# A change to a kernel

A Trainium2 kernel in Tile. Each change is traced through the code before it is run; then its result is given, and at the end why.

## The inputs

From the reference program:

~~~python
D_MODEL = 1024
BATCH = 1
SEQ = 512
DEPTH = 2
N_MIXERS = 2
N_SSD_LAYERS = (DEPTH + N_MIXERS - 1) // N_MIXERS
N_LRU_LAYERS = DEPTH // N_MIXERS
SSD_EXPAND = 2
SSD_D_INNER = SSD_EXPAND * D_MODEL
SSD_HEADDIM = 64
SSD_HEADS = SSD_D_INNER // SSD_HEADDIM
SSD_GROUPS = 4
SSD_HPG = SSD_HEADS // SSD_GROUPS
SSD_D_STATE = 128
SSD_CONV = 4
SSD_CHUNK = 128
SSD_CONV_DIM = SSD_D_INNER + 2 * SSD_GROUPS * SSD_D_STATE
SSD_IN_DIM = SSD_D_INNER + SSD_CONV_DIM + SSD_HEADS
LRU_WIDTH = 1280
LRU_HEADS = 10
LRU_BLOCK = LRU_WIDTH // LRU_HEADS
LRU_CONV = 4
LRU_C = 8.0
D_FF = 4 * D_MODEL
FFN_CONV = 3
EPS = 1e-6
N_EVEN = (DEPTH + 1) // 2
N_ODD = DEPTH // 2
HGRN_DIM = D_MODEL // 2
HGRN_HEAD_DIM = 128
HGRN_HEADS = HGRN_DIM // HGRN_HEAD_DIM
HGRN_CHUNK = 64
S5_DIM = D_MODEL - HGRN_DIM
S5_GROUP = 16
S5_GROUPS = S5_DIM // S5_GROUP
S5_STATE = 64
S5_DT_MIN = 1e-3
S5_DT_MAX = 1e-1
EVEN_IN = 4 * HGRN_DIM + S5_DIM
MLA_HEADS = 8
MLA_Q_RANK = 384
MLA_KV_RANK = 256
def setup_inputs(seed=0):
    out = dict(first_inputs(seed))
    for name, value in second_inputs(seed + 1).items():
        if name != "x":
            out[name + "_2"] = value
    return out
def setup_inputs(seed=0):
    import zlib
    import numpy as np
    out = dict(_drawn_inputs(seed))
    spreads = {}
    factors = {'ssd_conv_b': 3.292,
     'lru_b_gx': 8.0,
     'lru_b_ga': 8.0,
     'lru_b_out': 3.267,
     'ffn_conv_b': 3.815,
     'norm_mix_g_2': 6.161,
     'norm_ffn_g_2': 5.36,
     'final_norm_g_2': 8.309,
     'hgrn_lb_logits_2': 3.295,
     'hgrn_norm_g_2': 8.0,
     's5_a_re_2': 64.0,
     's5_a_im_2': 64.0,
     's5_log_dt_2': 64.0,
     's5_b_re_2': 64.0,
     's5_b_im_2': 64.0,
     's5_c_re_2': 64.0,
     's5_c_im_2': 64.0,
     's5_b_glu_2': 46.584,
     'mla_q_norm_g_2': 8.0,
     'mla_kv_norm_g_2': 8.0,
     'ffn_conv_b_2': 7.817}
    for name, (base, spread) in spreads.items():
        noise = np.random.default_rng([zlib.crc32(name.encode()), seed]).standard_normal(out[name].shape)
        drawn = base * np.exp(spread * noise) if base else spread * noise
        out[name] = __import__('jax').numpy.asarray(drawn.astype(out[name].dtype))
    for name, factor in factors.items():
        out[name] = (out[name] * factor).astype(out[name].dtype)
    return out
~~~

## The kernel

This version passes the check below. Parts that the changes do not touch are left out, as marked.

~~~python
import numpy as np
import concourse.bass as bass
import concourse.tile as tile
from concourse import mybir
from concourse.masks import make_identity
F32 = mybir.dt.float32
F32R = mybir.dt.float32r
I32 = mybir.dt.int32
AF = mybir.ActivationFunctionType
ALU = mybir.AluOpType
AX = mybir.AxisListType
PSUM = bass.MemoryType.PSUM
DRAM = bass.MemoryType.DRAM
P = 128
T = 512
KD = 8
# ... lines 17 to 26 left out
def _chunks(w, order, per):
    b = _blocks(w)
    ks = np.array([k for k, _ in order])
    js = np.array([j for _, j in order])
    g = b[ks, js]
    n = len(order) // per
# ... lines 33 to 60 left out
def layout(i):
    out, v = {}, Vec()
    def bc(a):
# ... lines 64 to 79 left out
    v.add("dtb", bc(i["ssd_dt_bias"][0]))
    v.add("alog", bc(i["ssd_a_log"][0]))
# ... lines 82 to 95 left out
    out["xT"] = np.ascontiguousarray(i["x"][0].T.reshape(KD, P, T).transpose(1, 0, 2))
# ... lines 97 to 110 left out
def weights(i, used):
# ... lines 112 to 127 left out
    bc = _by_channel(512)
    w = i["even_w_in_2"][0]
    w = np.concatenate([w[:, :2048], w[:, 2048 + bc]], 1)
    kj = [(k, j) for j in range(16, 20) for k in range(KD)]
    kj += [(k, j) for k in range(KD) for j in range(8, 12)]
    for h in range(4):
        kj += [(k, j) for j in (4 + h, h, 12 + h) for k in range(KD)]
    wo = i["even_w_out_2"][0]
    wo = np.concatenate([wo[:512], wo[512 + bc]], 0)
    parts.update(ein=_chunks(w, kj, 8), glu=_down(i["s5_w_glu_2"][0][bc][:, bc], _groups(4)),
# ... lines 138 to 163 left out
        self.pool, self.allocs = pool, allocs
    def tile(self, shape, dt, name, tag=None, bufs=None):
        kw = {k: v for k, v in (("tag", tag), ("bufs", bufs)) if v is not None}
        t = self.pool.tile(shape, dt, name=name, **kw)
        if tag is not None:
            self.allocs.setdefault((id(self), tag), []).append(t.tensor.name)
        return t
class Chunk:
    def __init__(self, halves):
        self.halves = halves
    def blk(self, n):
        hi, lo = self.halves[n // 4]
        s = slice((n % 4) * P, (n % 4) * P + P)
        return hi[:, s], lo[:, s]
class Weights:
    def __init__(self, c, ap):
        self.c, self.ap, self.n = c, ap, ap.shape[0]
        self.used, self.count, self.halves, self.raw = [], {}, [], None
        self.look, self.plan, self.done = 2, ("av",), 0
    def load(self):
        c, i = self.c, self.done // 2
        m = min(2, self.n - i)
        self.raw = c.wraw.tile([P, 2, 1024], F32, name="raw", tag="raw")
        if i:
            c.nc.sync.dma_start(self.raw[:, :m], self.ap[i:i + m].rearrange("j p f -> p j f"))
    def load_half(self, h):
        s = slice((h % 2) * T, (h % 2) * T + T)
        self.c.nc.sync.dma_start(self.raw[:, h // 2, s], self.ap[h // 2][:, s])
    def _half(self):
        c, h = self.c, self.done
        i = h // 2
        if h % 4 == 0 and h:
            self.load()
        r = self.raw[:, i % 2, (h % 2) * T:(h % 2) * T + T]
        hi = c.wsp.tile([P, T], F32R, name="wh", tag="wh")
        lo = c.wsp.tile([P, T], F32R, name="wl", tag="wl")
        e = self.plan[h % len(self.plan)]
        if e[0] == "a":
            c.nc.scalar.copy(hi, r)
        else:
            c.nc.vector.tensor_copy(hi, r)
        (c.nc.gpsimd if e[1] == "g" else c.nc.vector).tensor_tensor(lo, r, hi.bitcast(F32), op=ALU.subtract)
        self.halves.append((hi, lo))
        self.done += 1
    def ahead(self, n):
        while self.done < min(n, 2 * self.n):
            self._half()
    def next(self, name):
        i = len(self.used)
        self.used.append((name, self.count.get(name, 0)))
        self.count[name] = self.count.get(name, 0) + 1
        self.ahead(2 * i + 2 + self.look)
        return Chunk(self.halves[2 * i:2 * i + 2])
class Flow:
    def __init__(self):
        self.t, self.q, self.n = 0.0, [], 0
    def spawn(self, gen, prio, delay=0.0, cond=None):
        self.q.append([prio, self.n, gen, self.t + delay, cond])
        self.n += 1
# ... lines 223 to 238 left out
def build(tc, nc, aps, at, stages):
# ... lines 240 to 243 left out
    with ExitStack() as st:
# ... lines 245 to 249 left out
        main = pool("main")
# ... lines 251 to 256 left out
        V, A, G, PE = nc.vector, nc.scalar, nc.gpsimd, nc.tensor
        W = Weights(c, aps["w"])
        nv = aps["vec"].shape[1]
        vec = const.tile([P, nv], F32, name="vec")
        x = [main.tile([P, T], F32, name=f"x{k}") for k in range(KD)]
        A.preload_act_table_set("exp_and_others")
        nc.scalar.dma_start(vec[:, :16], aps["vec"][:, :16])
        W.load()
        for k in range(KD):
            nc.sync.dma_start(x[k], aps["xT"][:, k])
            if k in (0, 3):
                W.load_half(k // 3)
        for h in (2, 3):
            W.load_half(h)
        nc.sync.dma_start(vec[:, 16:], aps["vec"][:, 16:])
        def vc(name, j=0, n=1):
            o, m = at[name]
            assert j + n <= m
            return vec[:, o + j:o + j + n]
        ones = const.tile([P, P], F32, name="ones")
        G.memset(ones, 1.0)
        ident = const.tile([P, P], F32, name="ident")
        make_identity(nc, ident)
        epsb = const.tile([P, 1], F32, name="epsb")
        G.memset(epsb, EPS)
        eps4 = const.tile([P, 1], F32, name="eps4")
        G.memset(eps4, 4 * EPS)
        FINE = True
        HALF = (slice(0, 256), slice(256, 512))
        FULL = slice(0, T)
        def tmp(name, w=T, dt=F32):
            return wk.tile([P, w], dt, name=name, tag="t")
        def mmps(tag="mm"):
            if tag == "mm":
                return mmpool.tile([P, T], F32, name=tag, tag=tag)
            return c.ps.tile([P, T], F32, name=tag, tag=tag, bufs=c.psb[tag])
        def tt(o, a, b, op=ALU.mult, eng=None):
            (eng or V).tensor_tensor(o, a, b, op=op)
        def mm3(ps, w, xx, first, last):
            (wh, wl), (xh, xl) = w, xx
            PE.matmul(ps, lhsT=wh, rhs=xh, start=first, stop=False)
            PE.matmul(ps, lhsT=wh, rhs=xl, start=False, stop=False)
            PE.matmul(ps, lhsT=wl, rhs=xh, start=False, stop=last)
        def cut(xx, sl):
            return xx[0][:, sl], xx[1][:, sl]
        def proj(ps, ch, xs, k0=0):
            n = len(xs)
            for k in range(n):
                mm3(ps, ch.blk(k0 + k), xs[k], k == 0, k == n - 1)
        def split_to(hi, lo, src, eng=None):
            A.copy(hi, src)
            tt(lo, src, hi.bitcast(F32), ALU.subtract, eng=eng)
            return hi, lo
        def split(pl, src, name, bufs=1, eng=None):
            return split_to(pl.tile([P, T], F32R, name=name + "h", tag=name + "h", bufs=bufs),
                            pl.tile([P, T], F32R, name=name + "l", tag=name + "l", bufs=bufs), src, eng)
        def split_in(src, k):
            return split_to(main.tile([P, T], F32R, name=f"xh{k}", tag=f"xh{k}"),
                            main.tile([P, T], F32R, name=f"xl{k}", tag=f"xl{k}"), src)
        def add_square(s, t, k, sl=FULL, eng=None):
            if k == 0:
                A.activation(s[:, sl], t[:, sl], AF.Square)
            else:
                q = tmp("sq")
                A.activation(q[:, sl], t[:, sl], AF.Square)
                tt(s[:, sl], s[:, sl], q[:, sl], ALU.add, eng=eng)
        def log_exp():
            tc.keep_in_program_order(A.preload_act_table_set("natural_log_exp_and_others"))
        def inv_rms(r, s, n, sl=FULL, eps=None, load=True, fine=False):
            if load:
                log_exp()
            ps = mmps("ax")
            PE.matmul(ps[:, sl], lhsT=ones, rhs=s[:, sl], start=True, stop=True)
            A.activation(r[:, sl], ps[:, sl], AF.Ln, scale=1.0 / n, bias=epsb if eps is None else eps)
            A.activation(r[:, sl], r[:, sl], AF.Exp, scale=-0.5)
            if fine:
                m = tmp("m")
                A.activation(m[:, sl], ps[:, sl], AF.Identity, scale=1.0 / n, bias=epsb if eps is None else eps)
                V.scalar_tensor_tensor(m[:, sl], m[:, sl], -0.5, r[:, sl], op0=ALU.mult, op1=ALU.mult)
                tt(m[:, sl], m[:, sl], r[:, sl])
                V.scalar_tensor_tensor(r[:, sl], m[:, sl], 1.5, r[:, sl], op0=ALU.add, op1=ALU.mult)
        def new_s():
            return rpool.tile([P, T], F32, name="S", tag="S")
        def new_r():
            return rpool.tile([P, T], F32, name="R", tag="R")
        def rstd(tiles, n, eps=None, eng=None, r=None):
            s, r = new_s(), new_r() if r is None else r
            for k, t in enumerate(tiles):
                add_square(s, t, k, eng=eng)
            inv_rms(r, s, n, eps=eps, fine=FINE)
            return r
        class Entry:
            def __init__(self, gain):
                self.gain, self.xs, self.s, self.r = gain, [None] * KD, new_s(), None
                self.squared = False
            def put(self, k, sl=FULL, square=True):
                gk = vc(self.gain, k)
                if self.xs[k] is None:
                    self.xs[k] = (main.tile([P, T], F32R, name=f"xh{k}", tag=f"xh{k}"),
                                  main.tile([P, T], F32R, name=f"xl{k}", tag=f"xl{k}"))
                hi, lo = self.xs[k]
                self.last = A.activation(hi[:, sl], x[k][:, sl], AF.Identity, scale=gk)
                V.scalar_tensor_tensor(lo[:, sl], x[k][:, sl], gk, hi[:, sl].bitcast(F32),
                                       op0=ALU.mult, op1=ALU.subtract)
                if square:
                    add_square(self.s, x[k], k, sl, eng=G)
                    self.squared = True
            def norm(self, load=True):
                if self.r is None:
                    if not self.squared:
                        with tc.issue_after(self.last.ins):
                            for k in range(KD):
                                add_square(self.s, x[k], k)
                    self.r = new_r()
                    inv_rms(self.r, self.s, KD * P, load=load, fine=FINE)
                return self.r
        def down(name, hs, acc, first=None):
            n = len(hs)
            per = 8 // n
            for j in range(KD):
                if j % per == 0:
                    ch = W.next(name)
                ps = mmps(c.dn)
                proj(ps, ch, hs, k0=(j % per) * n)
                if first is None:
                    tt(acc[j], ps, acc[j], ALU.add)
                else:
                    first(acc[j], ps, j)
                yield n * 0.65, 0.0
        def copy_first(a, ps, j):
            A.copy(a, ps)
        def drain(gen):
            for _ in gen:
                pass
        def post_end(name, hs, acc, gpost, nxt, units, xo=None):
            n = len(hs)
            per = 8 // n
            W.look = 0
            log_exp()
            c.dn = "dn" if "dn" in c.psb else "ax"
            chs = [W.next(name) for _ in range(n)]
            s, r = new_s(), new_r()
            def dn(j, h):
                sl = HALF[h]
                ps = mmps(c.dn)
                for k in range(n):
                    mm3(ps[:, sl], chs[j // per].blk((j % per) * n + k), cut(hs[k], sl), k == 0, k == n - 1)
                tt(acc[j][:, sl], ps[:, sl], acc[j][:, sl], ALU.add)
                add_square(s, acc[j], j, sl)
            def newx(k, h):
                sl = HALF[h]
                t = tmp("nx")
                tt(t[:, sl], acc[k][:, sl], r[:, sl], eng=G)
                V.scalar_tensor_tensor(x[k][:, sl], t[:, sl], vc(gpost, k), (xo or x)[k][:, sl],
                                       op0=ALU.mult, op1=ALU.add)
                nxt.put(k, sl)
            for j in range(KD):
                dn(j, 0)
            for j in range(3):
                dn(j, 1)
            inv_rms(r, s, KD * P, HALF[0], load=False)
            for j in range(3, KD):
                dn(j, 1)
            for k in range(KD):
                newx(k, 0)
            uc = [W.next(u) for u in units]
            up = [mmps() for _ in units]
            for k in range(KD):
                for u, ps in zip(uc, up):
                    mm3(ps[:, HALF[0]], u.blk(k), cut(nxt.xs[k], HALF[0]), k == 0, k == KD - 1)
                if k == 1:
                    inv_rms(r, s, KD * P, HALF[1], load=False)
            for k in range(KD):
                newx(k, 1)
            for u, ps in zip(uc, up):
                for k in range(KD):
                    mm3(ps[:, HALF[1]], u.blk(k), cut(nxt.xs[k], HALF[1]), k == 0, k == KD - 1)
            W.look = 2
            return up
        def res_end(name, hs, nxt):
            n = len(hs)
            per = 8 // n
            for j in range(KD):
                if j % per == 0:
                    ch = W.next(name)
# ... lines 442 to 444 left out
                nxt.put(j)
            return []
        def final_end(name, hs):
            n = len(hs)
            per = 8 // n
            W.look = 0
            log_exp()
            c.dn = "dn" if "dn" in c.psb else "ax"
            chs = [W.next(name) for _ in range(n)]
            s, r = new_s(), new_r()
            def dn(j, h):
                sl = HALF[h]
                ps = mmps(c.dn)
                for k in range(n):
                    mm3(ps[:, sl], chs[j // per].blk((j % per) * n + k), cut(hs[k], sl), k == 0, k == n - 1)
                tt(x[j][:, sl], ps[:, sl], x[j][:, sl], ALU.add)
                add_square(s, x[j], j, sl)
            def outs(h):
                sl = HALF[h]
                for k in range(0, KD, 2):
                    o = tmp("o").rearrange("p (j t) -> p j t", j=2)
                    for j in range(2):
                        V.scalar_tensor_tensor(o[:, j], x[k + j][:, sl], vc("final", k + j), r[:, sl],
                                               op0=ALU.mult, op1=ALU.mult)
                    nc.sync.dma_start(aps["out"][:, k:k + 2, sl], o)
            for j in range(KD):
# ... lines 471 to 473 left out
            inv_rms(r, s, KD * P, HALF[0], load=False)
            for j in range(3, KD):
                dn(j, 1)
            outs(0)
            inv_rms(r, s, KD * P, HALF[1], load=False)
# ... lines 479 to 516 left out
        def ssd(pl, ent, pre, fin):
            NT = 24
            acc = x
            xs = ent.xs
            kept = dram.tile([P, KD, T], F32, name="kept")
            warm_up()
            U = pl.tile([P, P], F32, name="U")
            G.affine_select(U, ones, pattern=[[1, P]], base=0, channel_multiplier=-1,
                            compare_op=ALU.is_ge, fill=0.0)
            Lf = pl.tile([P, P], F32, name="Lf")
            G.affine_select(Lf, ones, pattern=[[-1, P]], base=0, channel_multiplier=1,
                            compare_op=ALU.is_gt, fill=0.0)
            L = pl.tile([P, P], F32R, name="L")
            V.tensor_copy(L, Lf)
            cwh = pl.tile([P, 5 * NT], F32, name="cwh")
            V.tensor_scalar(cwh, vc("scw", 0, 5 * NT), 0.5, None, op0=ALU.mult)
            def sm(name, dt=F32, w=P):
                return pl.tile([P, w], dt, name=name)
            dt, da, dtdec, etot = sm("dt"), sm("da"), sm("dtdec"), sm("etot")
            dah, dal = sm("dah", F32R), sm("dal", F32R)
            ecsh = pl.tile([32, T], F32R, name="ecsh")
            ecsl = pl.tile([32, T], F32R, name="ecsl")
            flow = Flow()
# ... lines 540 to 545 stand in the diff
                    PE.transpose(pt[:, q * 32:q * 32 + 32], dtT[:, q * P:q * P + P], ident[:32, :32])
                v = tmp("dtv", P)
                tt(v.rearrange("p (q h) -> p q h", q=4), pt[:, :P].rearrange("p (q h) -> p q h", q=4),
                   vc("dtb", 0, 32).unsqueeze(1).to_broadcast([P, 4, 32]), ALU.add)
                softplus(dt, v, P)
                ea = tmp("ea", 32)
                A.activation(ea, vc("alog", 0, 32), AF.Exp)
                V.scalar_tensor_tensor(da.rearrange("p (q h) -> p q h", q=4),
                                       dt.rearrange("p (q h) -> p q h", q=4), -1.0,
                                       ea.unsqueeze(1).to_broadcast([P, 4, 32]), op0=ALU.mult, op1=ALU.mult)
                V.tensor_copy(dah, da)
                tt(dal, da, dah.bitcast(F32), ALU.subtract)
                yield 0.5, 8.0
                pd = mmps("ax")
                PE.matmul(pd[:, :P], lhsT=Lf, rhs=da, start=True, stop=True)
                PE.matmul(pd[:, P:2 * P], lhsT=ones, rhs=da, start=True, stop=True)
                dec = tmp("dec", P)
                A.activation(dec, pd[:, :P], AF.Exp)
                tt(dtdec, dt, dec)
                A.activation(etot, pd[:, P:2 * P], AF.Exp)
                pc = mmps("ax")
                for q in range(4):
                    PE.matmul(pc[:32, q * P:q * P + P], lhsT=da[:, q * 32:q * 32 + 32], rhs=U,
                              start=True, stop=True)
                ecs = tmp("ecs")
                A.activation(ecs[:32], pc[:32], AF.Exp)
                A.copy(ecsh, ecs[:32])
                tt(ecsl, ecs[:32], ecsh.bitcast(F32), ALU.subtract)
                yield 1.3, 0.0
            def pad_in(ps):
                pad = padded("cp", 4)
                tt(pad[:, 3:], ps, R[0])
                return pad
            def conv_silu(pad, ch, name, bufs):
                w = [cwh[:, t * NT + ch:t * NT + ch + 1] for t in range(5)]
                o = conv("co", pad, 4, w[:4], w[4])
                th = tmp("th")
                A.activation(th, o, AF.Tanh)
                y = pl.tile([P, T], F32, name=name, tag=name, bufs=bufs)
                V.scalar_tensor_tensor(y, th, 1.0, o, op0=ALU.add, op1=ALU.mult)
                return y
            def b3(a, n, m):
                return a.unsqueeze(2).to_broadcast([P, n, m])
            def bcs(g, B, C, out):
                pb = mmps("ax")
                for q in range(4):
                    PE.transpose(pb[:, q * P:q * P + P], B[:, q * P:q * P + P], ident)
# ... lines 593 to 607 left out
            def core(g, qd, bc, xc, zs, gated):
                Bt, cbm, C, selr = bc
                xdt = pl.tile([P, 4, 256], F32, name="xdt", tag="xdt", bufs=2)
                xdd = tmp("xdd"), tmp("xdd")
                for q2 in range(2):
                    px = mmps("ax")
                    for q in range(2):
                        for j in range(2):
                            PE.transpose(px[:, (2 * q + j) * P:(2 * q + j) * P + P],
                                         xc[j][:, (2 * q2 + q) * P:(2 * q2 + q) * P + P], ident)
                    p4 = px.rearrange("p (q h e) -> p q h e", q=2, h=4)
                    def hd(a):
                        a = a.rearrange("p (q h) -> p q h", q=4)[:, 2 * q2:2 * q2 + 2]
                        return a[:, :, 8 * g + 4 * qd:8 * g + 4 * qd + 4].unsqueeze(3).to_broadcast([P, 2, 4, 64])
# ... lines 622 to 624 left out
                def seg(q):
                    h0 = q * 32 + 8 * g + 4 * qd
                    pg = mmps("ax")
                    for n, d in enumerate((dah, dal)):
                        u = tmp("ud", dt=F32R)
                        tt(u.rearrange("p (h l) -> p h l", h=4), U.unsqueeze(1).to_broadcast([P, 4, P]),
                           b3(d.bitcast(F32)[:, h0:h0 + 4], 4, P), eng=G)
# ... lines 632 to 641 left out
                for q in range(3):
# ... lines 643 to 649 left out
                    else:
                        hs_ = slice(q * 32 + 8 * g + 4 * qd, q * 32 + 8 * g + 4 * qd + 4)
# ... lines 652 to 666 left out
                for jj in range(2):
                    j = 2 * qd + jj
# ... lines 669 to 680 left out
                    V.scalar_tensor_tensor(y, xc[jj], vc("sd", ch), py[jj], op0=ALU.mult, op1=ALU.add)
                    tt(y[:, P:], y[:, P:], be[:, P:], ALU.add)
                    tt(zs[jj], y, zs[jj])
                    if j == 0:
                        sums[g] = new_s()
                    add_square(sums[g], zs[jj], j)
                    gated.append(zs[jj])
                    yield 1.0, 0.0
                st_.quads += 1
                if qd == 0:
# ... lines 691 to 693 left out
                inv_rms(rg, sums[g], 4 * P, eps=eps4)
                yield 0.9, 4.0, lambda: st_.downs >= g
                hs = []
                for j in range(4):
                    n = tmp("yn")
                    V.scalar_tensor_tensor(n, gated[j], vc("snorm", 4 * g + j), rg, op0=ALU.mult, op1=ALU.mult)
                    hs.append(split(pl, n, "hs", bufs=4, eng=G if g < 3 else None))
                st_.normed += 1
                yield 0.9, 0.0
                if g < 3:
                    def dn():
                        for n, d in enumerate(down("sout", hs, acc, copy_first if g == 0 else None)):
                            yield d + ((lambda: st_.quads == 8) if g == 2 and n == 2 else None,)
                        st_.downs += 1
                    flow.spawn(dn(), 5, 6.0)
                else:
                    drain(down("sout", hs[:2], acc))
                    st_.hs = hs[2:]
            def unit(tag="mm"):
                ps = mmps(tag)
                proj(ps, W.next("sin"), xs)
                return ps
            def dense():
                pd = unit()
                pre = [unit(), unit()]
                R[0] = ent.norm()
# ... lines 720 to 728 stand in the diff
                    return pad_in(unit()), 5.2
                for k in range(KD):
                    nc.sync.dma_start(kept[:, k], x[k])
                for g in range(4):
                    ps, d = one()
                    B = conv_silu(ps, 16 + g, "B", 1)
                    yield d, 0.0
                    ps, d = one()
                    C = conv_silu(ps, 20 + g, "C", 2)
                    bc, gated = [], []
                    flow.spawn(bcs(g, B, C, bc), 0, 9.0)
                    yield d, 0.0
                    for qd in range(2):
                        n = 2 * g + qd
                        yield 0.0, 0.0, lambda: st_.quads >= n - 1 and st_.normed >= g - 1 + qd
                        xc, zs = [], []
                        for j in range(2):
                            ps, d = one()
                            xc.append(conv_silu(ps, 4 * g + 2 * qd + j, "xc", 5))
                            yield d, 0.0
                        for j in range(2):
                            ps, d = unit(), 5.2
                            z = tmp("z")
                            tt(z, ps, R[0])
                            th = tmp("th")
                            A.activation(th, z, AF.Tanh, scale=0.5)
                            zt = pl.tile([P, T], F32, name="zs", tag="zs", bufs=7)
                            V.scalar_tensor_tensor(zt, th, 1.0, z, op0=ALU.add, op1=ALU.mult)
                            zs.append(zt)
                            yield d, 0.0
                        flow.spawn(core(g, qd, bc, xc, zs, gated), 0, 4.0)
            flow.spawn(dense(), 3)
            flow.run()
            xo = []
            for k in range(KD):
                t = pl.tile([P, T], F32, name="xo", tag="zs" if k < 7 else "xc", bufs=7 if k < 7 else 5)
                nc.scalar.dma_start(t, kept[:, k])
                xo.append(t)
            return fin("sout", st_.hs, acc, "norm_mix_post0", xo)
        def lru(pl, ent, pre, fin):
            acc = [pl.tile([P, T], F32, name=f"acc{j}") for j in range(KD)]
            NH = 10
            xs = ent.xs
            flow = Flow()
            pre = list(pre)
            def more(n):
                for _ in range(n):
                    ps = mmps("ax")
                    proj(ps, W.next("lin"), xs)
                    pre.append(ps)
# ... lines 779 to 795 left out
            hseq, held, done = {}, [None], [0]
            def unit():
                if pre:
                    return pre.pop(0)
                ps = mmps()
                proj(ps, W.next("lin"), xs)
                return ps
            def gates(pair, xb, xbs):
                hold = []
                for h in pair:
                    if h % 4 == 0:
                        held[0] = W.next("lg")
# ... lines 808 to 824 left out
                for n, h in enumerate(pair):
                    A.activation(ths[n], ths[n], AF.Sqrt, scale=0.25)
                    V.scalar_tensor_tensor(ths[n], ats[n], 1.0, ths[n], op0=ALU.add, op1=ALU.mult)
                    tt(gx[n], gx[n], ths[n], eng=G)
# ... lines 829 to 831 left out
                done[0] += 1
                yield 2.6, 0.0
            def dense():
                for p in range(0, NH, 2):
                    xb, xbs = {}, {}
                    yield 0.0, 0.0, lambda: done[0] >= p // 2 - 1
# ... lines 838 to 845 left out
                    flow.spawn(gates((p, p + 1), xb, xbs), 0, 9.0)
                prev = None
                for q, grp in enumerate((range(4), range(4, 8), range(8, 10))):
# ... lines 849 to 857 left out
                    if prev is not None:
                        yield from down("lout", prev, acc, bias_first if q == 1 else None)
# ... lines 860 to 863 left out
            flow.spawn(dense(), 3)
            flow.run()
            return fin("lout", held[0], acc, "norm_mix_post1")
# ... lines 867 to 890 left out
        def s5_tables(pl):
# ... lines 892 to 923 left out
            def cmul(orr, oi, xr, xi, yr, yi, u, w, eng=None):
                tt(u, xr, yr, eng=eng)
                tt(w, xi, yi, eng=eng)
                tt(orr, u, w, ALU.subtract, eng=eng)
                tt(u, xr, yi, eng=eng)
                tt(w, xi, yr, eng=eng)
                tt(oi, u, w, ALU.add, eng=eng)
# ... lines 931 to 975 left out
            for m in range(4):
# ... lines 977 to 981 left out
                bc = tmp("bc")
                nc.scalar.dma_start(bc, aps["s5bc"][m])
                B, B2, C, C2 = (bc[:, n * P:n * P + P] for n in range(4))
                bb, bb2, u = (big(n, P) for n in ("bb", "bb2", "bu"))
                tt(v3(bb), v3(B), b3(cre, 16))
                tt(v3(u), v3(B2), b3(cim, 16))
                tt(bb, bb, u, ALU.add)
# ... lines 989 to 994 left out
                G.tensor_copy(bbp[:, :, :16], v3(bb))
# ... lines 996 to 1006 left out
                tt(r4(H, 8), pw4(rvr, 8), f4(bb, 8), eng=G)
                tt(r4(W_, 8), pw4(rvi, 8), f4(bb2, 8), eng=G)
                tt(H[:, :1024], H[:, :1024], W_[:, :1024], ALU.add, eng=G)
# ... lines 1010 to 1021 left out
                tt(r4(D, 9), pw4(pwr, 9), f4(C, 9), eng=G)
                tt(r4(W_, 9), pw4(pwi, 9), f4(C2, 9), eng=G)
                tt(D, D, W_, ALU.subtract, eng=G)
# ... lines 1025 to 1048 left out
                for k in range(6):
# ... lines 1050 to 1053 left out
                    cmul(c3[:, :, n:2 * n], s3[:, :, n:2 * n], c3[:, :, :n], s3[:, :, :n], cn, sn, a_, b_, eng=G)
# ... lines 1055 to 1061 left out
        def even(pl, ent, pre, fin):
            def sm(name, w):
                return pl.tile([P, w], F32, name=name)
            pre, xs = list(pre), ent.xs
            while len(pre) < 4:
                ps = mmps("mm" if len(pre) < 3 else "ax")
                proj(ps, W.next("ein"), xs)
                pre.append(ps)
            r = ent.norm()
            flow = Flow()
# ... lines 1072 to 1100 left out
            def unit():
                if pre:
                    return pre.pop(0)
                ps = mmps()
                proj(ps, W.next("ein"), xs)
                return ps
            vt = [pl.tile([P, T], F32, name=f"v{q}") for q in range(4)]
            def dense():
                for m in range(4):
# ... lines 1110 to 1115 left out
                    flow.spawn(s5(m), 1, 8.0)
                pv = [mmps("mm" if q < 3 else "ax") for q in range(4)]
                for kk in range(4):
                    ch = W.next("ein")
                    for k2 in range(2):
                        k = 2 * kk + k2
                        wh, wl = ch.halves[k2]
                        for q in range(4):
# ... lines 1124 to 1126 left out
                            PE.matmul(pv[q], lhsT=xh, rhs=wl, start=False, stop=k == KD - 1)
# ... lines 1128 to 1133 left out
                for h in range(4):
# ... lines 1135 to 1145 left out
                    flow.spawn(head(h, *t), 0, 3.0)
# ... lines 1147 to 1168 left out
            def head(h, f, q, g):
# ... lines 1170 to 1198 left out
                for n in range(1, 7):
                    V.scalar_tensor_tensor(st[:, n], st[:, n - 1], eb[:, 64 * n + 63:64 * n + 64], ds[n],
                                           op0=ALU.mult, op1=ALU.add)
                yield 1.5, 5.0
                po = mmps("ax")
                for blk in range(4):
                    s = slice(blk * P, blk * P + P)
                    PE.matmul(po[:, s], lhsT=vt[blk][:, h * P:h * P + P], rhs=at_[:, s], start=True, stop=False)
                    for n in (2 * blk, 2 * blk + 1):
                        if n:
                            s = slice(n * 64, n * 64 + 64)
                            PE.matmul(po[:, s], lhsT=st[:, n - 1], rhs=q[:, s], start=False, stop=n % 2 == 1)
                o = tmp("o")
                A.copy(o, po)
                s = tmp("so")
                add_square(s, o, 0)
                yield 2.4, 4.0
                rr = tmp("ro")
                inv_rms(rr, s, P, load=False)
                V.scalar_tensor_tensor(o, o, hng[:, h:h + 1], rr, op0=ALU.mult, op1=ALU.mult)
                tt(o, o, g)
                hs[h] = split(pl, o, "hs", bufs=4)
                live[0] -= 1
                if h == 1:
                    flow.spawn(down("eout", hs[:2], x), 6, 4.0, lambda: sent[0] == 4)
                yield 0.9, 0.0
            def s5(m):
                yield 0.0, 0.0, lambda: ph[0] >= m and ph[2] >= m - 1
                W1 = pl.tile([P, 1024], F32, name="sE", tag="sE", bufs=1)
                nc.sync.dma_start(W1, s5t[m][:, :1024])
                up = pl.tile([P, 8, 64], F32, name="up", tag="up", bufs=2)
                nc.sync.dma_start(up, ud[m])
                yield 0.0, 4.0, lambda: ph[1] >= m
                W2 = pl.tile([P, 1536], F32, name="sR", tag="sR", bufs=1)
                nc.sync.dma_start(W2, s5t[m][:, 3072:])
                tc_, ts_, rho = (W2[:, n * T:n * T + T] for n in range(3))
                pX = mmps("ax")
# ... lines 1236 to 1252 left out
                tt(X, X, tc_, eng=G)
# ... lines 1254 to 1260 left out
                tt(Sc, Sc, tc_, eng=G)
# ... lines 1262 to 1285 left out
                if all(t is not None for t in z):
                    flow.spawn(glu(), 4, 5.0, lambda: ready[0])
            def glu():
                for m in range(4):
                    A.activation(z[m], z[m], AF.Gelu_apprx_tanh)
                zs = [split_in(z[k], k) for k in range(4)]
                for j in range(4):
                    if j % 2 == 0:
                        ch = W.next("glu")
                    ps = mmps()
                    proj(ps, ch, zs, k0=4 * (j % 2))
# ... lines 1297 to 1305 left out
                flow.spawn(dn(), 5, 3.0)
            flow.spawn(dense(), 3)
            flow.run()
            return fin("eout", hs[2:])
        def mla(pl, ent, pre, fin):
            SC = 192 ** -0.5
            xs = ent.xs
            flow = Flow()
# ... lines 1314 to 1336 left out
            def unit():
                ps = mmps()
                proj(ps, W.next("oin"), xs)
# ... lines 1340 to 1348 left out
            def lat_norm(g, out):
                n = len(out)
                rr = rstd(out, n * P, r=keep("r" + g))
# ... lines 1352 to 1358 left out
                return sp, rr
            def rotary(t, o):
# ... lines 1361 to 1364 left out
                tt(o, t, cosT, eng=G)
# ... lines 1366 to 1368 left out
            hs, live, done = [None] * 8, [0], [0]
            def latent_out(state, name, sp, rr, tag, bufs):
                if state[0] is None or state[2] == state[1]:
                    state[0], state[2] = W.next(name), 0
# ... lines 1373 to 1376 left out
                tt(o, ps, rr)
                return o
            def dense():
# ... lines 1380 to 1400 left out
                ch = [W.next("ukv"), W.next("ukv")]
# ... lines 1402 to 1415 left out
                for hp in range(4):
# ... lines 1417 to 1419 left out
                    for e in range(2):
# ... lines 1421 to 1428 left out
                        flow.spawn(attend(2 * hp + e, qn, qrr, kn), 0, 2.0)
                        yield 0.0, 0.0, lambda: live[0] < 3
            def attend(h, qn, qr, kn):
# ... lines 1432 to 1476 left out
                done[0] += 1
                yield 2.2, 0.0
                if done[0] == 4:
                    flow.spawn(down("oout", hs[:4], x), 5, 3.0)
                if done[0] == 6:
                    flow.spawn(down("oout", hs[4:6], x), 6, 3.0)
            flow.spawn(dense(), 3)
            flow.run()
            return fin("oout", hs[6:])
        def ffn(pl, ent, pre, fin, n, side=None):
            l, block = n % 2, 1 + n // 2
            if block == 1:
                nb, cw, cb = FF1, f"fcw{l}", f"fcb{l}"
                acc = [pl.tile([P, T], F32, name=f"acc{j}") for j in range(KD)]
            else:
                nb, cw, cb = FF2, f"f2cw{l}", f"f2cb{l}"
                acc = x
            nch = nb * (2 if block == 1 else 1)
            xs, pre = ent.xs, list(pre)
# ... lines 1496 to 1502 left out
            def unit(tag="mm", now=True):
                ps = mmps(tag)
                proj(ps, W.next(f"up{n}"), xs)
# ... lines 1506 to 1508 left out
            while len(pre) < 3:
                pre.append(unit(now=False))
            pre.append(unit("dn", False))
            r = ent.norm()
            pre += [unit("dn", False), unit("dn", False)]
            def up(b):
                pa, pb = pre.pop(0) if pre else unit(), pre.pop(0) if pre else unit()
# ... lines 1516 to 1527 left out
            for q, grp in enumerate(G_FF[nb]):
# ... lines 1529 to 1531 left out
                if prev is not None:
                    for j, _ in enumerate(down(f"down{n}", prev, acc, copy_first if block == 1 and q == 1 else None)):
# ... lines 1534 to 1538 left out
            if block == 1:
                return fin(f"down{n}", prev, acc, f"norm_ffn_post{l}")
            return fin(f"down{n}", prev)
        GAIN = {"ssd": "norm_mix_pre0", "ffn0": "norm_ffn_pre0", "lru": "norm_mix_pre1", "ffn1": "norm_ffn_pre1",
                "even": "norm_mix_g_20", "ffn2": "norm_ffn_g_20", "mla": "norm_mix_g_21", "ffn3": "norm_ffn_g_21"}
        UNITS = {"ffn2": ["up2"] * 3, "ffn0": ["up0"] * 3, "lru": ["lin"] * 3, "ffn1": ["up1"] * 3, "even": ["ein"] * 3}
        BANKS = {"ssd": dict(ax=3, y=2), "lru": dict(ax=5), "even": dict(ax=5), "mla": dict(ax=5)}
        PLAN = {"lru": ("vg",)}
        ent, pre = Entry(GAIN[stages[0]]), []
        for k in range(KD):
            ent.put(k, square=False)
            if k in (0, 3):
                W.ahead(1 + k // 3)
        for n, s in enumerate(stages):
            nxt = Entry(GAIN[stages[n + 1]]) if n + 1 < len(stages) else None
            def fin(name, hs, acc=None, gpost=None, xo=None):
                if acc is not None:
                    return post_end(name, hs, acc, gpost, nxt, UNITS[stages[n + 1]], xo)
                if nxt is not None:
                    return res_end(name, hs, nxt)
                return final_end(name, hs)
            W.plan = PLAN.get(s, ("av",))
            c.psb = BANKS.get(s, dict(ax=2, dn=3))
            c.dn = "dn" if "dn" in c.psb else "mm"
            with tc.tile_pool(name=s, bufs=1, reuse_waits="tile") as sb, \
                    tc.tile_pool(name=s + "ps", bufs=1, space=PSUM, reuse_waits="tile") as ps:
                pl, c.ps = Pool(sb, c.allocs), Pool(ps, c.allocs)
                keep.append((pl, c.ps))
                if s.startswith("ffn"):
                    side = s5_tables(pl) if s == "ffn1" else None
                    pre = ffn(pl, ent, pre, fin, int(s[3]), side)
                else:
                    pre = {"ssd": ssd, "lru": lru, "even": even, "mla": mla}[s](pl, ent, pre, fin)
            ent = nxt
    return W.used
def in_order(tc, nc, allocs):
    first = {}
    for i in nc.cur_bb.bb.instructions:
        for o in i.outs:
            if isinstance(o, mybir.BassSymbolicTensorAccessPattern):
                first.setdefault(o.bass_ap.tensor.name, i)
    for names in allocs.values():
        w = [first[n] for n in names if n in first]
        for a, b in zip(w[:-1], w[1:]):
            tc.add_manual_dep(b, a.name, mybir.DependencyInfo(
                mybir.DependencyClass.NoSync, mybir.DependencyReason.DATA), reason="buffers in order")
STAGES = ("ssd", "ffn0", "lru", "ffn1", "even", "ffn2", "mla", "ffn3")
def kernel(**inputs):
# ... lines 1587 to 1591 left out
    aps = {n: nc.dram_tensor(n, a.shape, mybir.dt.from_np(a.dtype), kind="ExternalInput").ap()
           for n, a in arrays.items()}
    aps["w"] = nc.dram_tensor("w", (N_CHUNKS, P, 1024), F32, kind="ExternalInput").ap()
    aps["out"] = nc.dram_tensor("out", (P, KD, T), F32, kind="ExternalOutput").ap()
# ... lines 1596 to 1600 left out
    return np.ascontiguousarray(o.transpose(2, 1, 0).reshape(1, T, KD * P))
~~~

## The check

Each version is built for the chip and then run in the instruction-level simulator with its race detector on. The run must end, and the outputs must be finite and agree with the reference within bounds. A version can fail by a data race, a semaphore race, a deadlock, NaN or inf, wrong values, a read of memory that it has not written, or a refusal by the build. The simulator fills memory that was never written with NaN and refuses most reads of bytes that still belong to an earlier tile. Tile gives a tile its slot at its first write; tiles of one tag take their slots in the order in which the code first writes them, while other ready work may be reordered; a deadlock over slots is found when the kernel is built.

## Change 1, to the kernel above

~~~diff
--- before.py
+++ after.py
@@ -540,6 +540,7 @@
             st_ = Ctx()
             st_.quads, st_.downs, st_.normed = 0, 0, 0
             R, sums = [None], {}
+            DTS = 36.0
             def dts(dtT):
                 pt = mmps("ax")
                 for q in range(4):
@@ -720,9 +721,9 @@
                 pre += [unit("y"), unit("y")]
                 dtT = pl.tile([32, T], F32, name="dtT", tag="xdt", bufs=2)
                 tt(dtT, pd[:32], R[0][:32])
-                flow.spawn(dts(dtT), 0, 24.0)
+                pre = [pad_in(ps) for ps in pre]
+                flow.spawn(dts(dtT), 0, DTS)
                 yield 26.0, 0.0
-                pre = [pad_in(ps) for ps in pre]
                 def one():
                     if pre:
                         return pre.pop(0), 0.0
~~~

### Trace

1. The hunks in order.
- Hunk 1 adds the Python constant `DTS = 36.0`. It touches no buffer.
- Hunk 2 moves `pre = [pad_in(ps) for ps in pre]` ahead of the spawn and the 26.0 yield. This touches two "mm" PSUM tiles, two "y" PSUM tiles, the "cp" pads and `R[0]`.
- Hunk 2 also raises the delay of `dts(dtT)` from 24.0 to 36.0. This moves the emission of the writes to `dt, da, dtdec, etot, dah, dal, ecsh, ecsl`.

2. Moved pads: does `tt(pad[:, 3:], ps, R[0])` have its inputs? `pre` is filled by two `unit()` and two `unit("y")`, and `R[0] = ent.norm()` stands above. Both versions make four pads in one row before `one()` pops any, so the number of live "cp" pads is the same. The op runs on VectorE with one PSUM input, a fp32 SBUF input and an SBUF output, which is legal. `padded` is left out, but its call is unchanged. This hunk frees the banks earlier and closes on `return pre.pop(0), 0.0`, which still finds four pads.

3. `dtT` is written by `tt(dtT, pd[:32], R[0][:32])` before the spawn and read by the transposes in `dts`. It takes a slot of "xdt" with bufs=2. The first `core` takes a second slot, so a later `dts` is not blocked by that allocation.

4. Delay: who reads the results of `dts`, and is there a condition that waits for them? `core` takes `dt` and `dtdec` through `hd(a)`, and `seg` reads `dah` and `dal`. The spawn is `flow.spawn(core(g, qd, bc, xc, zs, gated), 0, 4.0)` with no cond. The dense conditions name only `st_.quads` and `st_.normed`, neither of which `dts` sets. Only the modelled times therefore order writer before reader.

5. Old times, with t = 0 at the spawn. `Flow.run` is left out; `spawn` stores priority, number and `self.t + delay`, and yields carry cost and delay.
- Dense yields 26.0 and t is 26. `dts` (24) runs part one and yields 0.5, 8.0, so it is due at 34.5.
- Dense emits B, C and two xc at cost 0.0, then two z units at 5.2 each: 31.7, then 36.9.
- Part two of `dts` is due and writes `dtdec`, `etot`, `ecsh` and `ecsl`. The first `core` is spawned only afterwards. Order is right.

6. New times.
- t is 26 and `dts` is due at 36, so only dense runs. B and C are emitted at 26, and `bcs` is due at 35. Two xc cost 0.0. The first z gives 31.2 and the second gives 36.4.
- At 36.4 part one of `dts` runs: it writes `dt`, `da`, `dah` and `dal`, costs 0.5 (t = 36.9), and is due again near 44.9.
- `bcs` runs with some cost b, its tail being left out. Dense then spawns `core`, due at 40.9 + b.
- For qd=1, `st_.quads >= 0 and st_.normed >= 0` holds, so dense emits another xc unit at 5.2 and t is 42.1 + b.
- `core` is due at this point. Part two of `dts` is due only if b is at least 2.8.

7. How large is b? A full unit of 24 matmuls over 512 columns costs 5.2, and the four small transposes of `dts` cost 0.5. `bcs` starts with four 128-wide transposes, and the rest is not printed. A cost of 1 to 2 is the likely size, which leaves t at 43 to 44, below 44.9. `core` then runs first.

8. What does `core` meet? Before any printed yield it does the px transposes and uses `hd(...)`, whose shape fits `dt` and `dtdec`; the consuming lines 622 to 624 are left out. `dtdec` is written only by `tt(dtdec, dt, dec)` in part two. The tiles `etot`, `ecsh` and `ecsl` come from part two as well. A read traced before the write gets no read-after-write dependency, and the later write is ordered behind the read instead. The tile has no written contents at that read.

9. Later trips: once part two is emitted, later cores see good data, so only the first quad is exposed. Table sets, semaphores and DMA of `kept` are untouched in kind.

10. The pad move closes. The 36.0 delay plus the inner 8.0 passes the first `core` at about 42 to 44. The forecast is a read of `dtdec` before anything has written it. The open point is the unprinted cost of `bcs` and the scheduler's tie rule, which could still put part two first.

Verdict before the run: it reads memory that it has not written, or goes out of bounds (chance of passing: 27 in 100).

### Result

The version read memory that it had not written, or went out of bounds.

~~~text
RuntimeError: Attempt to read data for sbuf tensor dtdec_187 (id: 48) accessed memory that's uninitialized
~~~

## Trying a fix

Steps 4, 7 and 8 found it: dtdec_187 is the tile `dtdec`, and 48 is its id. `DTS = 36.0` lets the first `core` precede part two of `dts`. A repair must supply a readiness condition; gating `core` covers every `dts` result and keeps both changed lines.

~~~diff
--- before.py
+++ after.py
@@ -540,4 +540,5 @@
             st_ = Ctx()
             st_.quads, st_.downs, st_.normed = 0, 0, 0
+            st_.dts = False
             R, sums = [None], {}
             DTS = 36.0
@@ -573,4 +574,5 @@
                 A.copy(ecsh, ecs[:32])
                 tt(ecsl, ecs[:32], ecsh.bitcast(F32), ALU.subtract)
+                st_.dts = True
                 yield 1.3, 0.0
             def pad_in(ps):
@@ -758,5 +760,5 @@
                             zs.append(zt)
                             yield d, 0.0
-                        flow.spawn(core(g, qd, bc, xc, zs, gated), 0, 4.0)
+                        flow.spawn(core(g, qd, bc, xc, zs, gated), 0, 4.0, lambda: st_.dts)
             flow.spawn(dense(), 3)
             flow.run()
~~~

The flag rises only after `dtdec`, `etot`, `ecsh` and `ecsl` are emitted, so every `core` read follows its write. `dts` waits on no flag, so the condition is met in time. Dense may emit the second quad's two xc tiles meanwhile: four of five slots. The risk is that a later first quad overlaps the second over the two "y" banks, or that left-out lines of `bcs` need `dts`; both look unlikely. Chance of passing: 84 in 100.

The patched version passed the check.

The pass confirms that gating `core` on `st_.dts` cures the fault under the check; it was not run on a chip. Both changed lines stay, and the first `core` is now emitted after part two of `dts`. "must supply a readiness condition" is too strong: a shorter delay could restore the order. "covers every `dts` result" guesses at left-out lines of `bcs`. `bcs` fills `bc` for `core`, and no printed condition of `core` waits for that, so this order too rests on modelled times.

## Why change 1 failed

The deciding rule is one of tracing order, and the message agrees with it: emission order fixes which write a read depends on, and a read emitted before the first write has no producer. Before the change only the modelled delays protected these lines, by putting both halves of `dts` first.

A chip would be harmed too: nothing makes the read follow the write, so the first quad would use leftover SBUF bytes (not run).

The trace in hindsight. Steps 4 and 6 decided the case, and both hold. Recounted: 26 + 5.2 + 5.2 = 36.4; 36.4 + 0.5 + 8.0 = 44.9; 36.9 + b + 5.2 = 42.1 + b, which is below 44.9 for b under 2.8. The old times, 34.5 against 36.9, also hold.

Step 7 guessed the cost of `bcs` as "1 to 2"; its lines are left out, as is `Flow.run`. Step 8 rested on unprinted lines for the use of `dtdec`. The first result settles that use and the emission order, though not b itself, and the pass of the patched version agrees. The tie rule remains unprinted.

To carry over. When a delay in a cooperative emission scheduler is changed, add up the later yields of the delayed generator as well, and check that each consumer of its tiles is still emitted after the writes that it reads. A condition set after the last write keeps that order whatever the delays are; modelled times keep it only while their sums allow it.
